# A change to a kernel

A Trainium2 kernel in Tile. Each change is traced through the code before it is run; then its result is given, and at the end why.

## The inputs

From the reference program:

~~~python
D_MODEL = 1024
BATCH = 1
SEQ = 256
DEPTH = 2
GRID_W = 64
CTX_LEN = 256
EPS = 1e-6
CHUNK = 64
F32 = jnp.float32
NA_HEAD_DIM = 64
NA_WIDTH = D_MODEL // 2
NA_HEADS = NA_WIDTH // NA_HEAD_DIM
WIN_ROWS = 8
WIN_COLS = 16
COL_BLOCK = 16
HG_WIDTH = D_MODEL // 2
HG_HEAD_DIM = 128
HG_HEADS = HG_WIDTH // HG_HEAD_DIM
EVEN_IN = 3 * NA_WIDTH + 5 * HG_WIDTH
EVEN_MIX = NA_WIDTH + HG_WIDTH
SSD_INNER = 2 * D_MODEL
SSD_HEAD_DIM = 64
SSD_HEADS = SSD_INNER // SSD_HEAD_DIM
SSD_GROUPS = 4
SSD_STATE = 128
SSD_CONV = 3
SSD_XBC = SSD_INNER + 2 * SSD_GROUPS * SSD_STATE
SSD_IN = SSD_INNER + SSD_XBC + 2 * SSD_HEADS
D_FF = ((8 * D_MODEL // 3 + 127) // 128) * 128
FFN_CONV = 3
N_EVEN = (DEPTH + 1) // 2
N_ODD = DEPTH // 2
kernel_name = 'hybrid_natten_hgrn2_ssd_prefix_dit'
~~~

The reference program's inputs, by name, type and shape:

~~~text
x: float32 [1, 256, 1024]
c: float32 [1, 1024]
ctx: float32 [1, 256, 1024]
c_ctx: float32 [1024]
w_mod: float32 [2, 1024, 6144]
b_mod: float32 [2, 6144]
norm_mix: float32 [2, 1024]
norm_ffn: float32 [2, 1024]
ffn_w_up: float32 [2, 1024, 5632]
ffn_conv_w: float32 [2, 3, 2816]
ffn_conv_b: float32 [2, 2816]
ffn_w_down: float32 [2, 2816, 1024]
hy_w_in: float32 [1, 1024, 4096]
hy_w_out: float32 [1, 1024, 1024]
na_q_gain: float32 [1, 64]
na_k_gain: float32 [1, 64]
na_rpb: float32 [1, 8, 15, 31]
hg_out_gain: float32 [1, 128]
hg_lb_fwd: float32 [3, 512]
hg_lb_bwd: float32 [3, 512]
ssd_w_in: float32 [1, 1024, 5184]
ssd_conv_w: float32 [1, 3, 3072]
ssd_conv_b: float32 [1, 3072]
ssd_dt_bias_fwd: float32 [1, 32]
ssd_dt_bias_bwd: float32 [1, 32]
ssd_a_log_fwd: float32 [1, 32]
ssd_a_log_bwd: float32 [1, 32]
ssd_d: float32 [1, 32]
ssd_norm_gain: float32 [1, 2048]
ssd_w_out: float32 [1, 2048, 1024]
~~~

## The kernel

This version passes the check below. Parts that the changes do not touch are left out, as marked.

~~~python
from contextlib import ExitStack, nullcontext
import numpy as np
import concourse.bass as bass
import concourse.tile as tile
from concourse import mybir
F32 = mybir.dt.float32
F32R = mybir.dt.float32r
I32 = mybir.dt.int32
U8 = mybir.dt.uint8
AF = mybir.ActivationFunctionType
ALU = mybir.AluOpType
AX = mybir.AxisListType
P = 128
T = 512
S = 256
NK = 8
D_FF = 2816
NFF = D_FF // P
FF_CHUNKS = ((0, 8), (8, 7), (15, 7))
EPS = 1e-6
NEG = -1e30
STREAMS = (0, 1)
BATCH = 4
def cust(ap, off, dims):
    return bass.AP(tensor=ap.tensor, offset=ap.offset + off,
                   ap=[list(ap.ap[0])] + [list(d) for d in dims])
def mod_cols(g, kt):
    if g == 0:
        return kt, 8 + kt
    if g == 2:
        return 24 + kt, 32 + kt
    i = (16 if kt < 4 else 40) + 2 * (kt % 4)
    return i, i + 1
class Net:
    def __init__(self, tc, ctx, ins, out):
        self.tc, self.nc, self.ctx, self.i, self.out = tc, tc.nc, ctx, ins, out
        nc = self.nc
        pool = lambda name, bufs, **kw: ctx.enter_context(tc.tile_pool(name=name, bufs=bufs, **kw))
# ... lines 39 to 46 left out
        def load(name, shape, dt=F32, eng=None):
            t = c.tile(shape, dt, name=f"c_{name}")
            (eng or nc.scalar).dma_start(t, ins[name])
            return t
        self.cc = load("cc", [P, NK, 2], eng=nc.sync)
        self.ident = load("ident", [P, P])
        self.gains = load("gains", [P, 4, NK])
        self.bmod = load("bmod", [P, 2, 48])
        self.h = self.main.tile([P, NK, T], F32, name="h")
        self.ones = c.tile([P, P], F32, name="ones")
        nc.vector.memset(self.ones, 1.0)
        self.eps = c.tile([P, 1], F32, name="eps")
        nc.vector.memset(self.eps, EPS)
        self.c15 = c.tile([P, 1], F32, name="c15")
        nc.vector.memset(self.c15, 1.5)
        self.modT = c.tile([P, 2, 48, 2], F32, name="modT")
        self.A = c.tile([P, 2, 2, NK, 2], F32, name="A")
        self.pending, self.loaded, self.open = [], [], None
        s = c.tile([P, NK, 38], F32, name="silu_c")
# ... lines 66 to 69 left out
    def load_params(self):
        self.small = self.load("small", [P, 32])
        self.fconv = self.load("fconv", [P, 2, NFF, 4])
        self.sconv = self.load("sconv", [P, 24, 4])
    def act_set(self, n, after):
        with self.tc.issue_after(after.ins):
            self.nc.scalar.add_instruction(mybir.InstLoadActFuncSet(
                name=self.nc.get_next_instruction_name(), act_func_set_id=n, engine=mybir.EngineType.Activation,
                ins=[], outs=[]))
    def nm(self, s):
        self.n += 1
        return f"{s}_{self.n}"
    def ps_a(self):
        return self.psA.tile([P, T], F32, tag="a", name=self.nm("a"))
    def ps_s(self):
        return self.psS.tile([P, T], F32, tag="s", name=self.nm("s"))
    def ps_b(self, tag="b"):
        if self.ps0:
            return self.ps0.tile([P, T], F32, tag=tag, bufs=2 if tag == "b" else 1, name=self.nm(tag))
        return self.psB.tile([P, T], F32, tag="b", name=self.nm("b"))
    def open_psum(self, start):
        if start:
            self.es0 = ExitStack()
            self.ps0 = self.es0.enter_context(self.tc.tile_pool(name="ps0", bufs=1, space=bass.MemoryType.PSUM))
        else:
            self.es0.close()
            self.ps0 = None
            self.psB = self.ctx.enter_context(self.tc.tile_pool(name="psB", bufs=3, space=bass.MemoryType.PSUM))
    def wsplit(self, src, shape):
        nc = self.nc
        n = shape[1] * shape[2]
        raw = self.w.tile([P, 1024], F32, tag="raw", bufs=4, name=self.nm("raw"))[:, :n]
        nc.sync.dma_start(raw.rearrange("p (a b) -> p a b", a=shape[1]), src)
        hi = self.w.tile([P, 1024], F32R, tag="whi", bufs=4, name=self.nm("whi"))[:, :n]
        lo = self.w.tile([P, 1024], F32R, tag="wlo", bufs=4, name=self.nm("wlo"))[:, :n]
        nc.scalar.copy(hi, raw)
        nc.vector.tensor_tensor(out=lo, in0=raw, in1=hi.bitcast(F32), op=ALU.subtract)
        v = lambda t: t.rearrange("p (a b) -> p a b", a=shape[1])
        return v(hi), v(lo)
    def mm3(self, ps, whi, wlo, xhi, xlo, first, last):
        mm = self.nc.tensor.matmul
        mm(ps, whi, xlo, start=first, stop=False)
        mm(ps, whi, xhi, start=False, stop=False)
        mm(ps, wlo, xhi, start=False, stop=last)
    def proj(self, ps, src, xhi, xlo, k0=0, nk=NK, first=True, last=True, toks=slice(0, T)):
        whi, wlo = self.wsplit(src, [P, nk, P])
        for k in range(nk):
            self.mm3(ps, whi[:, k, :], wlo[:, k, :], xhi[:, k0 + k, toks], xlo[:, k0 + k, toks],
                     first and k == 0, last and k == nk - 1)
    def proj_tm(self, pss, srcs, xhi, xlo, tiles, width):
        kb = 1024 // width
        for b, src in enumerate(srcs):
            whi, wlo = self.wsplit(src, [P, kb, width])
            for kk in range(kb):
                k = b * kb + kk
                for ps, tt in zip(pss, tiles):
                    tok = slice(tt * P, (tt + 1) * P)
                    mm = self.nc.tensor.matmul
                    mm(ps, xhi[:, k, tok], wlo[:, kk, :], start=(k == 0), stop=False)
                    mm(ps, xhi[:, k, tok], whi[:, kk, :], start=False, stop=False)
                    mm(ps, xlo[:, k, tok], whi[:, kk, :], start=False, stop=(k == NK - 1))
    def mod_load(self, l, g, k0, n, m, pool=None, bufs=3):
        w = (pool or self.w).tile([P, NK, 2 * P], F32, tag="wm", bufs=bufs, name=self.nm("wm"))
        self.nc.sync.dma_start(w, self.i["wmod"][l, g, k0 + m])
        return w, l, g, k0, n, m
    def mod_block(self, w, l, g, k0, n, m):
        nc = self.nc
        if m == 0:
            self.mps = self.ps_b("m")
        ps = self.mps
        for k in range(NK):
            j = k % 4
            nc.tensor.matmul(ps[32 * j:32 * j + 32, :2 * P], self.silu_c[:, k, 6 - 2 * m:38 - 2 * m], w[:, k, :],
                             start=(m == 0 and k < 4), stop=(m == n - 1 and k >= 4))
        if m < n - 1:
            return None
        rows = self.w.tile([P, 2 * P], F32, tag="mrow", bufs=1, name=self.nm("mrow"))
        nc.vector.tensor_copy(rows, ps[:, :2 * P])
        return ps, rows, l, g, k0, n
    def mod_finish(self, ps, rows, l, g, k0, n):
# ... lines 150 to 154 left out
        res = self.w.tile([P, 2, 8], F32, tag="mres", bufs=2, name=self.nm("mres"))[:, :, :2 * n]
        nc.vector.tensor_reduce(out=res, in_=cust(ps, 2 * P, [[P, 2], [1, 2 * n], [32, 4]]), axis=AX.X, op=ALU.add)
        dst = cust(self.modT[:, l, i0, :], 0, [[2 * dc, 2], [2 * dm, n], [1, 2]])
        bias = cust(self.bmod[:, l, i0:i0 + 1], 0, [[dc, 2], [dm, n], [0, 2]])
# ... lines 159 to 164 left out
    def queue(self, l, groups, size):
        self.pending += [(l, g, k0, size, m) for g in groups for k0 in range(0, NK, size) for m in range(size)]
        self.fetch()
    def fetch(self):
        while self.pending and len(self.loaded) < 3:
            self.loaded.append(self.mod_load(*self.pending.pop(0)))
    def flush(self):
        if self.open:
            self.mod_finish(*self.open)
            self.open = None
    def bg(self, n=1, after=None):
        for _ in range(n):
            self.flush()
            if self.loaded:
                with self.tc.issue_after(after.ins) if after else nullcontext():
                    self.open = self.mod_block(*self.loaded.pop(0))
                self.fetch()
    def mod_now(self, *a):
        self.mod_finish(*self.mod_block(*self.mod_load(*a)))
    def mod(self, l, chunk, k, s):
        return self.modT[:, l, chunk * 8 + k, s:s + 1]
    def rsqrt(self, out, ps, n):
        self.nc.scalar.activation(out, ps, AF.Ln, bias=self.eps, scale=1.0 / n)
        self.nc.scalar.activation(out, out, AF.Exp, scale=-0.5)
    def rsqrt_few(self, y, x, n, pool):
        nc = self.nc
        c = y.shape[-1]
        v, t = (pool.tile([P, 4], F32, tag=g, bufs=1, name=self.nm(g))[:, :c] for g in ("rsv", "rst"))
        nc.vector.tensor_scalar(out=v, in0=x, scalar1=1.0 / n, scalar2=EPS, op0=ALU.mult, op1=ALU.add)
        yi = y.bitcast(I32)
        nc.vector.tensor_scalar(out=yi, in0=v.bitcast(I32), scalar1=1, scalar2=None, op0=ALU.logical_shift_right)
        nc.vector.tensor_scalar(out=yi, in0=yi, scalar1=-1.0, scalar2=float(0x5F3759DF), op0=ALU.mult, op1=ALU.add)
        for _ in range(3):
            nc.vector.tensor_tensor(out=t, in0=y, in1=y, op=ALU.mult)
            nc.vector.scalar_tensor_tensor(out=t, in0=t, scalar=-0.5, in1=v, op0=ALU.mult, op1=ALU.mult)
            nc.vector.scalar_tensor_tensor(out=y, in0=t, scalar=1.5, in1=y, op0=ALU.add, op1=ALU.mult)
    def sumsq(self, k, tok):
        nc = self.nc
        n = tok.stop - tok.start
        if k == 0:
            self.acc = self.w.tile([P, T], F32, tag="nacc", bufs=1, name=self.nm("nacc"))[:, :n]
            nc.scalar.activation(self.acc, self.h[:, k, tok], AF.Square)
            return
        sq = self.w.tile([P, T], F32, tag="nsq", bufs=1, name=self.nm("nsq"))[:, :n]
        nc.scalar.activation(sq, self.h[:, k, tok], AF.Square)
        nc.vector.tensor_tensor(out=self.acc, in0=self.acc, in1=sq, op=ALU.add)
    def norm_r(self, n, meanwhile=None):
        nc = self.nc
        nt = n // P
        ps = self.ps_b()
        for b in range(nt):
            last = nc.tensor.matmul(ps[:, b:b + 1], self.acc[:, b * P:(b + 1) * P], self.ones[:, 0:1], start=True, stop=True)
        if meanwhile:
            meanwhile(last)
        r = self.w.tile([P, 4], F32, tag="nr", bufs=1, name=self.nm("nr"))[:, :nt]
        self.rsqrt_few(r, ps[:, :nt], 1024, self.w)
        pr = self.ps_b()[:, :n]
        for b in range(nt):
            nc.tensor.matmul(pr[:, b * P:(b + 1) * P], r[:, b:b + 1].to_broadcast([P, P]), self.ident, start=True, stop=True)
        return pr
    def first_norm(self, p):
        nc = self.nc
        ps = self.ps_b()
        tile_ = lambda tag, bufs: p.tile([P, T], F32, tag=tag, bufs=bufs, name=self.nm(tag))
        acc = None
        for k in range(NK):
            if k % 2 == 0:
                nc.sync.dma_start(self.h[:, k:k + 2], self.i["xT"][:, k:k + 2])
            sq = tile_("fsq", 4)
            if k == NK - 1:
                nc.vector.tensor_tensor(out=sq, in0=self.h[:, k], in1=self.h[:, k], op=ALU.mult)
            else:
                last = nc.scalar.activation(sq, self.h[:, k], AF.Square)
            if 3 <= k < 6:
                nc.vector.tensor_tensor(out=sq, in0=sq, in1=acc, op=ALU.add)
            acc = sq
            if not 2 <= k < 5:
                nc.tensor.matmul(ps, self.ones, sq, start=(k == 0), stop=(k == NK - 1))
        self.act_set(6, last)
        r, t = tile_("fr", 1), tile_("ft", 1)
        self.rsqrt(r, ps, 1024)
        nc.scalar.activation(t, r, AF.Square)
        nc.vector.scalar_tensor_tensor(out=t, in0=ps, scalar=1024 * EPS, in1=t, op0=ALU.add, op1=ALU.mult)
        nc.scalar.activation(t, t, AF.Identity, scale=-0.5 / 1024, bias=self.c15)
        nc.vector.tensor_tensor(out=r, in0=r, in1=t, op=ALU.mult)
        return r
    def norm_u(self, l, which, k, r, xhi, xlo, streams, pool, balance=True):
        nc = self.nc
        lo_t = streams[0] * S
        toks = slice(lo_t, (streams[-1] + 1) * S)
        n = toks.stop - toks.start
        t = pool.tile([P, T], F32, tag="nt", bufs=2, name=self.nm("nt"))[:, :n]
        if balance:
            nc.vector.tensor_tensor(out=t, in0=self.h[:, k, toks], in1=r, op=ALU.mult)
        for s in streams:
            tok, rel = slice(s * S, (s + 1) * S), slice(s * S - lo_t, s * S - lo_t + S)
            a, sh = self.A[:, l, which, k, s:s + 1], self.mod(l, (0, 3)[which], k, s)
            if balance:
                nc.scalar.activation(t[:, rel], t[:, rel], AF.Identity, bias=sh, scale=a)
                continue
            nc.vector.scalar_tensor_tensor(out=t[:, rel], in0=self.h[:, k, tok], scalar=a, in1=r[:, rel],
                                           op0=ALU.mult, op1=ALU.mult)
            u = nc.scalar.activation(xhi[:, k, tok], t[:, rel], AF.Identity, bias=sh)
            nc.vector.scalar_tensor_tensor(out=xlo[:, k, tok], in0=t[:, rel], scalar=sh, in1=xhi[:, k, tok].bitcast(F32),
                                           op0=ALU.add, op1=ALU.subtract)
        return self.split_to(xhi[:, k, toks], xlo[:, k, toks], t) if balance else u
    def norm_mod(self, l, which, xhi, xlo, streams, pool):
        self.bg(2)
        r = self.norm_r(S * len(streams), lambda i: self.bg(2, i))
        for k in range(NK):
            self.norm_u(l, which, k, r, xhi, xlo, streams, pool, False)
    def residual(self, l, chunk, n, ps, streams, final=False):
        for s in streams:
            off = s * S if len(streams) == 2 else 0
            self.nc.vector.scalar_tensor_tensor(
                out=self.h[:, n, s * S:(s + 1) * S], in0=ps[:, off:off + S], scalar=self.mod(l, chunk, n, s),
                in1=self.h[:, n, s * S:(s + 1) * S], op0=ALU.mult, op1=ALU.add)
        if final:
            self.sumsq(n, slice(streams[0] * S, (streams[-1] + 1) * S))
    def split_to(self, hi, lo, src):
        c = self.nc.scalar.copy(hi, src)
        self.nc.vector.tensor_tensor(out=lo, in0=src, in1=hi.bitcast(F32), op=ALU.subtract)
        return c
    def conv3(self, out, ps, cw, nseq):
        nc = self.nc
        nc.scalar.activation(out, ps, AF.Identity, bias=cw[:, 3:4], scale=cw[:, 1:2])
        o = out.rearrange("p (s t) -> p s t", s=nseq)
        a = ps.rearrange("p (s t) -> p s t", s=nseq)
        nc.vector.scalar_tensor_tensor(out=o[:, :, 1:], in0=a[:, :, :S - 1], scalar=cw[:, 0:1], in1=o[:, :, 1:],
                                       op0=ALU.mult, op1=ALU.add)
        nc.vector.scalar_tensor_tensor(out=o[:, :, :S - 1], in0=a[:, :, 1:], scalar=cw[:, 2:3],
                                       in1=o[:, :, :S - 1], op0=ALU.mult, op1=ALU.add)
    def ffn(self, l, streams, xhi, xlo, last):
        nc, tc = self.nc, self.tc
        n = S * len(streams)
        toks = slice(streams[0] * S, (streams[-1] + 1) * S)
        with tc.tile_pool(name=f"ffn{l}", bufs=1) as p:
            self.norm_mod(l, 1, xhi, xlo, streams, p)
            for c, (f0, nf) in enumerate(FF_CHUNKS):
                hh = p.tile([P, NK, n], F32R, tag="hh", name=self.nm("hh"))
                hl = p.tile([P, NK, n], F32R, tag="hl", name=self.nm("hl"))
                for j in range(nf):
                    f = f0 + j
                    pa, pv = self.ps_a()[:, :n], self.ps_s()[:, :n]
                    self.proj(pa, self.i["wup"][l, f], xhi, xlo, toks=toks)
                    self.proj(pv, self.i["wup"][l, NFF + f], xhi, xlo, toks=toks)
                    if not last and f % 2 == 1 and f < 8:
                        self.bg()
                    if f == (1 if last else 9):
                        self.flush()
                    t = p.tile([P, n], F32, tag="t", bufs=2, name=self.nm("t"))
                    self.conv3(t, pa, self.fconv[:, l, f, :], len(streams))
                    nc.scalar.activation(t, t, AF.Gelu_apprx_tanh)
                    nc.vector.tensor_tensor(out=t, in0=t, in1=pv, op=ALU.mult)
                    self.split_to(hh[:, j, :], hl[:, j, :], t)
                for m in range(NK):
                    ps = self.ps_a()[:, :n]
                    self.proj(ps, self.i["wdn"][l, m, :, f0:f0 + nf], hh, hl, nk=nf, toks=slice(0, n))
                    self.residual(l, 5, m, ps, streams, not last and c == len(FF_CHUNKS) - 1)
                    if last and c == len(FF_CHUNKS) - 1:
                        nc.scalar.dma_start(self.out[:, m, :], self.h[:, m, S:T])
    def hgrn_consts(self, p):
        nc = self.nc
        x = p.tile([P, 2, 3, 4], F32, name="lbx")
        nc.scalar.dma_start(x, self.i["hg_lb"])
        m = p.tile([P, 2, 4], F32, name="lbm")
        nc.vector.tensor_tensor(out=m, in0=x[:, :, 0], in1=x[:, :, 1], op=ALU.max)
        nc.vector.tensor_tensor(out=m, in0=m, in1=x[:, :, 2], op=ALU.max)
        nc.vector.tensor_tensor(out=x, in0=x, in1=m.unsqueeze(2).to_broadcast([P, 2, 3, 4]), op=ALU.subtract)
        nc.scalar.activation(x, x, AF.Exp)
        o = p.tile([P, 2, 4], F32, name="lbo")
        lb = p.tile([P, 2, 4], F32, name="lb")
        nc.vector.tensor_tensor(out=o, in0=x[:, :, 1], in1=x[:, :, 2], op=ALU.add)
        nc.vector.tensor_tensor(out=m, in0=o, in1=x[:, :, 0], op=ALU.add)
        nc.vector.reciprocal(m, m)
        nc.vector.tensor_tensor(out=lb, in0=x[:, :, 0], in1=m, op=ALU.mult)
        nc.vector.tensor_tensor(out=o, in0=o, in1=m, op=ALU.mult)
        return lb, o
    def hgrn_pair(self, pr, xhi, xlo, p, lb, om, first=None):
        nc = self.nc
        win = self.i["win0"]
        W2 = 2 * T
        q, gate = self.h[:, 2 * pr:2 * pr + 2], self.h[:, 4 + 2 * pr:6 + 2 * pr]
        Q = p.tile([P, 2, 2, T], F32, tag="Q", bufs=2, name=self.nm("Q"))
        K = p.tile([P, 2, 2, T], F32, tag="K", bufs=2, name=self.nm("K"))
        f = p.tile([P, 2, 2, T], F32, tag="f", bufs=1, name=self.nm("f"))
        v = p.tile([P, 4, 2, P], F32, tag="v", bufs=2, name=self.nm("v"))
# ... lines 352 to 375 left out
        pv = [(self.ps_a() if b < 3 else self.ps_s())[:, 0:256] for b in range(4)]
        self.proj_tm(pv, [self.i["wi0"][pr, b] for b in range(2)], xhi, xlo, range(4), 256)
        self.bg(2)
        for tt in range(4):
            nc.scalar.copy(v[:, tt].rearrange("p a b -> p (a b)"), pv[tt])
        att = p.tile([P, 2, 2, 2, S], F32, tag="att", bufs=1, name=self.nm("att"))
        attc = p.tile([P, 8, 32], F32, tag="attc", bufs=1, name=self.nm("attc"))
# ... lines 383 to 392 left out
        for m in (0, 1, 2, 4, 8, 16, 32, 64):
            lev = m.bit_length()
            if m < 32:
                kc = p.tile([P, 2, T], F32, tag="kc", bufs=2, name=self.nm("kc"))
# ... lines 397 to 446 left out
        for hh in range(2):
# ... lines 448 to 454 left out
        for hh in range(2):
# ... lines 456 to 461 left out
        kT = p.tile([P, 2, 2, 2, P], F32, tag="kT", bufs=1, name=self.nm("kT"))
        Sx = p.tile([P, 2, 2, P], F32, tag="Sx", bufs=1, name=self.nm("Sx"))
# ... lines 464 to 476 left out
        for hh in range(2):
            ps = self.ps_b()
            for st in STREAMS:
# ... lines 480 to 483 left out
                if st == 1:
                    for d in (0, 1):
                        nc.tensor.matmul(o, Sx[:, d, hh], Q[:, 1 - d, hh, S:T], start=False, stop=(d == 1))
            y = self.h[:, 4 + 2 * pr + hh]
            sq = p.tile([P, T], F32, tag="sq", bufs=2, name=self.nm("sq"))
            last = nc.scalar.activation(sq, ps, AF.Square)
            if hh == 0:
                self.act_set(6, last)
# ... lines 492 to 497 left out
    def attention(self, xhi, xlo, mhi, mlo, p):
        nc = self.nc
        win = self.i["win0"]
        va = p.tile([P, 4, T], F32, name="va")
        pv = [self.ps_a() if b < 3 else self.ps_s() for b in range(4)]
        self.proj_tm(pv, [self.i["wv0"][b] for b in range(4)], xhi, xlo, range(4), 512)
        self.bg(3)
        for tt in range(4):
            last = nc.scalar.copy(va[:, tt], pv[tt])
        self.act_set(6, last)
        def heads(i):
            qs = p.tile([P, 2, T], F32R, tag="qs", bufs=2, name=self.nm("qs"))
            ks = p.tile([P, 2, T], F32R, tag="ks", bufs=2, name=self.nm("ks"))
            kl = p.tile([P, T], F32R, tag="kl", bufs=2, name=self.nm("kl"))
            for dst, base, col in ((qs, 0, 0), (ks, 4, 1)):
# ... lines 513 to 515 left out
                sq = p.tile([P, T], F32, tag="sq", bufs=2, name=self.nm("sq"))
# ... lines 517 to 520 left out
                t = p.tile([P, T], F32, tag="rt", bufs=2, name=self.nm("rt"))
# ... lines 522 to 536 left out
        def mix(i, qs, ks, kl):
            for st in (0, 1):
# ... lines 539 to 541 left out
                for e in range(2):
                    hd, rows = 2 * i + e, slice(64 * e, 64 * e + 64)
                    pT = p.tile([P, 4, S], F32, tag="pT", bufs=3, name=self.nm("pT"))
                    pTs.append(pT)
                    for qt in range(2):
# ... lines 547 to 550 left out
                        if st == 1:
                            bias = p.tile([P, S], F32, tag="bias", bufs=3, name=self.nm("bias"))
                            nc.sync.dma_start(bias, self.i["bias"][hd, qt])
                            nc.vector.tensor_tensor(out=ps[:, S:], in0=ps[:, S:], in1=bias, op=ALU.add)
                        sm = p.tile([P, 4], F32, tag="sm", bufs=4, name=self.nm("sm"))
                        nc.vector.tensor_reduce(out=sm[:, 0:1], in_=ps, axis=AX.X, op=ALU.max, negate=True)
                        pr = p.tile([P, T], F32, tag="pr", bufs=3, name=self.nm("pr"))[:, :w]
# ... lines 558 to 576 left out
    def hybrid(self, xhi, xlo):
        nc, tc = self.nc, self.tc
        with ExitStack() as es:
            p0 = es.enter_context(tc.tile_pool(name="hy0", bufs=1))
            self.open_psum(True)
            first = [self.ps_a() if n < 3 else self.ps_s() for n in range(5)]
            with tc.tile_pool(name="nm0", bufs=1) as p:
# ... lines 584 to 588 left out
                for k in range(NK):
# ... lines 590 to 593 left out
                    u = self.norm_u(0, 0, k, r, xhi, xlo, STREAMS, p, False)
                    last = u if k == 2 else last
                    for n in range(7):
                        self.mm3(first[n], whi[:, n], wlo[:, n], xhi[:, k], xlo[:, k], k == 0, k == NK - 1)
            with tc.issue_after(last.ins):
                self.load_params()
                self.masks = p0.tile([P, 5, 32], U8, name="masks")
                self.id32 = p0.tile([P, 32], F32, name="id32")
                nc.scalar.dma_start(self.id32, self.i["id32"])
                self.blk2 = p0.tile([P, P], F32, name="blk2")
                nc.scalar.dma_start(self.blk2, self.i["blk2"])
                with tc.tile_pool(name="mkw", bufs=1) as p:
                    mf = p.tile([P, 5, 32], F32, name="mf")
# ... lines 607 to 609 left out
            self.qkg = p0.tile([P, 2], F32, name="qkg")
# ... lines 611 to 613 left out
            with tc.tile_pool(name="hg", bufs=1) as p:
                for pr in range(2):
                    self.hgrn_pair(pr, xhi, xlo, p, lb, om, first if pr == 0 else None)
            p = es.enter_context(tc.tile_pool(name="na", bufs=1))
            mhi = p.tile([P, 4, T], F32R, name="mhi")
            mlo = p.tile([P, 4, T], F32R, name="mlo")
# ... lines 620 to 626 left out
            for n in range(NK):
                ps = self.ps_a()
                whi, wlo = self.wsplit(self.i["wo0"][n], [P, NK, P])
                for c, k in enumerate((4, 5, 6, 7, 0, 1, 2, 3)):
                    hi, lo = (xhi, xlo) if k >= 4 else (mhi, mlo)
                    self.mm3(ps, whi[:, k], wlo[:, k], hi[:, k], lo[:, k], c == 0, c == 7)
                self.residual(0, 2, n, ps, STREAMS, True)
    def ssd(self, xhi, xlo):
        nc, tc = self.nc, self.tc
        with ExitStack() as es:
            with tc.tile_pool(name="nm1", bufs=1) as pn:
                self.norm_mod(1, 0, xhi, xlo, STREAMS, pn)
            keep = es.enter_context(tc.tile_pool(name="dec", bufs=1))
            p = es.enter_context(tc.tile_pool(name="ssd", bufs=1))
            dec, sums = self.ssd_decays(xhi, xlo, keep, p)
            yhi = p.tile([P, 16, S], F32R, name="yhi")
            ylo = p.tile([P, 16, S], F32R, name="ylo")
            for g in range(4):
                self.ssd_group(g, xhi, xlo, p, dec, yhi, ylo, sums if g == 0 else None)
                self.bg(1)
            self.flush()
            acc = {}
            for n, b in [(n, b) for b in (0, 1) for n in range(5)] + [(n, b) for n in range(5, NK) for b in (0, 1)]:
                if b == 0:
                    acc[n] = (self.ps_s() if n in (3, 4) else self.ps_a())[:, :S]
                self.proj(acc[n], self.i["wo1"][n, b], yhi, ylo, k0=8 * b, first=(b == 0), last=(b == 1),
                          toks=slice(0, S))
                if b == 1:
                    self.residual(1, 2, n, acc[n], (1,), True)
    def ssd_decays(self, xhi, xlo, keep_pool, p):
        nc = self.nc
        d = {}
        keep = lambda name, shape, dt=F32: keep_pool.tile(shape, dt, name=name)
        d["cbc"] = nc.dram_tensor("cum_scratch", [2, 2, 32, P], F32, kind="Internal").ap()
# ... lines 661 to 669 left out
        t1, t2 = (p.tile([P, 8, P], F32, tag=g, bufs=1, name=self.nm(g)) for g in ("bcF", "bcB"))
        t3 = p.tile([P, 2, 8, 64], F32, tag="ys", bufs=1, name=self.nm("ys"))
        t4 = p.tile([P, 8, 64], F32, tag="wx", bufs=2, name=self.nm("wx"))
# ... lines 673 to 675 left out
        MID_F, MID_B, LE, GE, GT, LT = range(6)
        ps = self.ps_a()
        self.proj(ps, self.i["wdt"], xhi, xlo)
        self.bg(2)
        bias, alog = self.small[:, 3:4], self.small[:, 4:5]
        ab, e, l, t = (t3[:, i // 2, 4 * (i % 2):4 * (i % 2) + 4].rearrange("p a b -> p (a b)") for i in range(4))
        rl, ll = (t4[:, 4 * i:4 * i + 4].rearrange("p a b -> p (a b)") for i in range(2))
        for st in STREAMS:
# ... lines 684 to 686 left out
        nc.scalar.activation(e, ab, AF.Exp, scale=-1.0)
        av = keep("av", [P, 1])
        nc.scalar.activation(av, alog, AF.Exp)
        nc.scalar.activation(l, e, AF.Ln, bias=1.0)
        ts = nc.vector.tensor_scalar
        tt = nc.vector.tensor_tensor
        ts(out=t, in0=e, scalar1=-0.25, scalar2=1.0 / 3, op0=ALU.mult, op1=ALU.add)
        tt(out=t, in0=t, in1=e, op=ALU.mult)
# ... lines 695 to 699 left out
        tt(out=l, in0=l, in1=rl, op=ALU.add)
        ts(out=ll, in0=l, scalar1=av, scalar2=-1.0, op0=ALU.mult, op1=ALU.mult)
        def sums():
            pt = self.ps_b()
            for i, src in enumerate((l, ll)):
# ... lines 705 to 749 left out
            for dr in (0, 1):
                tt(out=d["wc"][:, dr], in0=d["wc"][:, dr], in1=tok[:, 0, :, 0, dr], op=ALU.mult)
            nc.vector.tensor_copy(d["dtB"], tok[:, 0, :, 1, 1])
        return d, sums
    def ssd_group(self, g, xhi, xlo, p, d, yhi, ylo, before=None):
        nc = self.nc
        win = self.i["win1"]
        mm = nc.tensor.matmul
        tt = nc.vector.tensor_tensor
        tl = lambda shape, tag, bufs=1: p.tile(shape, F32, tag=tag, bufs=bufs, name=self.nm(tag))
        hs = slice(g * 8, g * 8 + 8)
        xt = tl([P, 4, 4, P], "xt")
        Bt = tl([P, 4, P], "Bt")
        BT = tl([P, T], "BT")
        CT = tl([P, S], "CT")
        for i in range(6):
            idx = (16 + g, 20 + g, *(4 * g + c for c in range(4)))[i]
            n, toks = (S, slice(S, T)) if i == 1 else (T, slice(0, T))
            ps = self.ps_a()[:, :n]
            self.proj(ps, win[idx], xhi, xlo, toks=toks)
            dst = (BT, CT)[i] if i < 2 else tl([P, T], "xf", 2)
            self.conv3(dst, ps, self.sconv[:, idx, :], n // S)
            nc.scalar.activation(dst, dst, AF.Silu)
# ... lines 773 to 778 left out
        if before:
            before()
            self.bg(2)
        pz = [self.ps_s() for _ in range(2)]
        self.proj_tm(pz, [self.i["wz1"][g, b] for b in range(4)], xhi, xlo, (2, 3), 512)
        z = [self.h[:, 2 * b:2 * b + 2, 0:S] for b in (0, 1)]
        for b in (0, 1):
            nc.scalar.activation(z[b], pz[b].rearrange("p (a c) -> p a c", a=2), AF.Silu)
        bc_p = lambda a: a.unsqueeze(2).to_broadcast([P, 8, 64])
        xv = lambda b: xt[:, b].rearrange("p i c -> p (i c)").rearrange("p (h e) -> p h e", h=8)
        Sc, Sn = tl([P, 2, 8, 64], "Sc"), tl([P, 2, 8, 64], "Sn")
        for dr in (0, 1):
# ... lines 791 to 806 left out
        nc.vector.tensor_copy(cb.rearrange("p a b -> p (a b)"), pcb[:, :S])
        sm = tl([P, 4], "sm", 2)
        ys = tl([P, 2, 8, 64], "ys")
        for b in (0, 1):
# ... lines 811 to 823 left out
            tt(out=bcF, in0=bcF, in1=cb[:, b].unsqueeze(1).to_broadcast([P, 8, P]), op=ALU.mult)
            st = ((Sc, Sn), (Sn, Sc))[b]
            y, y2 = ys[:, b], tl([P, 8, 64], "wx", 2)
            v3 = lambda a: a.rearrange("p (h e) -> p h e", h=8)
            tt(out=y, in0=xv(2 + b), in1=bc_p(coef), op=ALU.mult)
            for dr in (0, 1):
                pq = self.ps_b()
                mm(pq, CT[:, b * P:(b + 1) * P], st[dr][:, dr].rearrange("p h e -> p (h e)"), start=True, stop=True)
                tt(out=y2, in0=v3(pq), in1=bc_p(d["expc"][:, dr, b, hs]), op=ALU.mult)
# ... lines 833 to 836 left out
            tt(out=y, in0=y, in1=v3(py), op=ALU.add)
            yf = y.rearrange("p h e -> p (h e)")
            y2d = yf.rearrange("p (a c) -> p a c", a=2)
# ... lines 840 to 843 left out
        for b in (0, 1):
            yf = ys[:, b].rearrange("p h e -> p (h e)")
            nc.vector.tensor_scalar(out=yf, in0=yf, scalar1=rr[:, b:b + 1], scalar2=None, op0=ALU.mult)
            pt = self.ps_b()
            for c in range(4):
                nc.tensor.transpose(pt[:, c * P:(c + 1) * P], yf[:, c * P:(c + 1) * P], self.ident)
# ... lines 850 to 856 left out
    def run(self):
        xhi = self.main.tile([P, NK, T], F32R, name="xhi")
        xlo = self.main.tile([P, NK, T], F32R, name="xlo")
        self.hybrid(xhi, xlo)
        self.ffn(0, STREAMS, xhi, xlo, False)
        self.ssd(xhi, xlo)
        self.ffn(1, (1,), xhi, xlo, True)
# ... lines 864 to 878 left out
def _bias_index():
    q = np.arange(S)
    r, c = q // 64, q % 64
    dr = r[None, :] - r[:, None] + 7
    dc = c[None, :] - c[:, None] + 15
    start = np.clip(c - 8, 0, 48)[:, None]
    inside = (c[None, :] >= start) & (c[None, :] < start + 16)
    return np.where(inside, dr * 31 + np.clip(dc, 0, 30), 15 * 31)
# ... lines 887 to 928 left out
def kernel(**inputs):
# ... lines 930 to 934 left out
    ins = {k: nc.dram_tensor(f"in_{k}", v.shape, mybir.dt.from_np(v.dtype), kind="ExternalInput").ap()
           for k, v in arrays.items()}
    out = nc.dram_tensor("out_h", (P, NK, S), F32, kind="ExternalOutput").ap()
# ... lines 938 to 943 left out
~~~

## The check

Each version is built for the chip and then run in the instruction-level simulator with its race detector on. The run must end, and the outputs must be finite and agree with the reference within bounds. A version can fail by a data race, a semaphore race, a deadlock, NaN or inf, wrong values, a read of memory that it has not written, or a refusal by the build. The simulator fills memory that was never written with NaN and refuses most reads of bytes that still belong to an earlier tile. Tile gives a tile its slot at its first write; tiles of one tag take their slots in the order in which the code first writes them, while other ready work may be reordered; a deadlock over slots is found when the kernel is built.

## Change 1, to the kernel above

~~~diff
--- before.py
+++ after.py
@@ -200,27 +200,27 @@
             nc.vector.scalar_tensor_tensor(out=y, in0=t, scalar=1.5, in1=y, op0=ALU.add, op1=ALU.mult)
     def sumsq(self, k, tok):
         nc = self.nc
-        n = tok.stop - tok.start
         if k == 0:
-            self.acc = self.w.tile([P, T], F32, tag="nacc", bufs=1, name=self.nm("nacc"))[:, :n]
-            nc.scalar.activation(self.acc, self.h[:, k, tok], AF.Square)
+            self.acc = self.w.tile([P, T], F32, tag="nacc", bufs=1, name=self.nm("nacc"))
+            nc.scalar.activation(self.acc[:, tok], self.h[:, k, tok], AF.Square)
             return
-        sq = self.w.tile([P, T], F32, tag="nsq", bufs=1, name=self.nm("nsq"))[:, :n]
+        sq = self.w.tile([P, T], F32, tag="nsq", bufs=2, name=self.nm("nsq"))[:, tok]
         nc.scalar.activation(sq, self.h[:, k, tok], AF.Square)
-        nc.vector.tensor_tensor(out=self.acc, in0=self.acc, in1=sq, op=ALU.add)
-    def norm_r(self, n, meanwhile=None):
-        nc = self.nc
-        nt = n // P
+        nc.vector.tensor_tensor(out=self.acc[:, tok], in0=self.acc[:, tok], in1=sq, op=ALU.add)
+    def norm_r(self, st, meanwhile=None):
+        nc = self.nc
         ps = self.ps_b()
-        for b in range(nt):
-            last = nc.tensor.matmul(ps[:, b:b + 1], self.acc[:, b * P:(b + 1) * P], self.ones[:, 0:1], start=True, stop=True)
+        for b in range(2):
+            t0 = st * S + b * P
+            last = nc.tensor.matmul(ps[:, b:b + 1], self.acc[:, t0:t0 + P], self.ones[:, 0:1], start=True, stop=True)
         if meanwhile:
             meanwhile(last)
-        r = self.w.tile([P, 4], F32, tag="nr", bufs=1, name=self.nm("nr"))[:, :nt]
-        self.rsqrt_few(r, ps[:, :nt], 1024, self.w)
-        pr = self.ps_b()[:, :n]
-        for b in range(nt):
-            nc.tensor.matmul(pr[:, b * P:(b + 1) * P], r[:, b:b + 1].to_broadcast([P, P]), self.ident, start=True, stop=True)
+        r = self.w.tile([P, 4], F32, tag="nr", bufs=2, name=self.nm("nr"))[:, :2]
+        self.rsqrt_few(r, ps[:, :2], 1024, self.w)
+        pr = self.ps_b()
+        for b in range(2):
+            nc.tensor.matmul(pr[:, st * S + b * P:st * S + (b + 1) * P], r[:, b:b + 1].to_broadcast([P, P]), self.ident,
+                             start=True, stop=True)
         return pr
     def first_norm(self, p):
         nc = self.nc
@@ -248,39 +248,56 @@
         nc.scalar.activation(t, t, AF.Identity, scale=-0.5 / 1024, bias=self.c15)
         nc.vector.tensor_tensor(out=r, in0=r, in1=t, op=ALU.mult)
         return r
-    def norm_u(self, l, which, k, r, xhi, xlo, streams, pool, balance=True):
-        nc = self.nc
-        lo_t = streams[0] * S
-        toks = slice(lo_t, (streams[-1] + 1) * S)
-        n = toks.stop - toks.start
-        t = pool.tile([P, T], F32, tag="nt", bufs=2, name=self.nm("nt"))[:, :n]
-        if balance:
-            nc.vector.tensor_tensor(out=t, in0=self.h[:, k, toks], in1=r, op=ALU.mult)
+    def norm_u(self, l, which, k, r, xhi, xlo, streams=STREAMS):
+        nc = self.nc
+        t = self.w.tile([P, T], F32, tag="nsq", bufs=2, name=self.nm("nt"))
         for s in streams:
-            tok, rel = slice(s * S, (s + 1) * S), slice(s * S - lo_t, s * S - lo_t + S)
+            tok = slice(s * S, (s + 1) * S)
             a, sh = self.A[:, l, which, k, s:s + 1], self.mod(l, (0, 3)[which], k, s)
-            if balance:
-                nc.scalar.activation(t[:, rel], t[:, rel], AF.Identity, bias=sh, scale=a)
-                continue
-            nc.vector.scalar_tensor_tensor(out=t[:, rel], in0=self.h[:, k, tok], scalar=a, in1=r[:, rel],
+            nc.vector.scalar_tensor_tensor(out=t[:, tok], in0=self.h[:, k, tok], scalar=a, in1=r[:, tok],
                                            op0=ALU.mult, op1=ALU.mult)
-            u = nc.scalar.activation(xhi[:, k, tok], t[:, rel], AF.Identity, bias=sh)
-            nc.vector.scalar_tensor_tensor(out=xlo[:, k, tok], in0=t[:, rel], scalar=sh, in1=xhi[:, k, tok].bitcast(F32),
+            u = nc.scalar.activation(xhi[:, k, tok], t[:, tok], AF.Identity, bias=sh)
+            nc.vector.scalar_tensor_tensor(out=xlo[:, k, tok], in0=t[:, tok], scalar=sh, in1=xhi[:, k, tok].bitcast(F32),
                                            op0=ALU.add, op1=ALU.subtract)
-        return self.split_to(xhi[:, k, toks], xlo[:, k, toks], t) if balance else u
-    def norm_mod(self, l, which, xhi, xlo, streams, pool):
-        self.bg(2)
-        r = self.norm_r(S * len(streams), lambda i: self.bg(2, i))
+        return u
+    def norm_mod(self, l, which, xhi, xlo, st, meanwhile=None):
+        r = self.norm_r(st, meanwhile)
         for k in range(NK):
-            self.norm_u(l, which, k, r, xhi, xlo, streams, pool, False)
-    def residual(self, l, chunk, n, ps, streams, final=False):
+            self.norm_u(l, which, k, r, xhi, xlo, (st,))
+    def proj_by_stream(self, pss, srcs, xs, after=None):
+        ws = [self.wsplit(src, [P, src.shape[1], P]) for src in srcs]
+        for s in STREAMS:
+            tok = slice(s * S, (s + 1) * S)
+            for ps, (whi, wlo) in zip(pss, ws):
+                order = [(k, *xs(k)) for k in range(whi.shape[1])]
+                order.sort(key=lambda o: -o[3])
+                for c, (k, hi, lo, _) in enumerate(order):
+                    self.mm3(ps[:, tok], whi[:, k], wlo[:, k], hi[:, tok], lo[:, tok], c == 0, c == len(order) - 1)
+            if after:
+                after(s)
+    def residual(self, l, chunk, n, ps, streams):
         for s in streams:
             off = s * S if len(streams) == 2 else 0
             self.nc.vector.scalar_tensor_tensor(
                 out=self.h[:, n, s * S:(s + 1) * S], in0=ps[:, off:off + S], scalar=self.mod(l, chunk, n, s),
                 in1=self.h[:, n, s * S:(s + 1) * S], op0=ALU.mult, op1=ALU.add)
-        if final:
-            self.sumsq(n, slice(streams[0] * S, (streams[-1] + 1) * S))
+    def out_tiles(self, l, chunk, srcs, xs, which, xhi, xlo):
+        for n in range(NK - 3):
+            ps = self.ps_a()
+            whi, wlo = self.wsplit(srcs[n], [P, srcs[n].shape[1], P])
+            order = [(k, *xs(k)) for k in range(whi.shape[1])]
+            order.sort(key=lambda o: -o[3])
+            for c, (k, hi, lo, _) in enumerate(order):
+                self.mm3(ps, whi[:, k], wlo[:, k], hi, lo, c == 0, c == len(order) - 1)
+            self.residual(l, chunk, n, ps, STREAMS)
+            self.sumsq(n, slice(0, T))
+        pss = [self.ps_a() for _ in range(3)]
+        def after(s):
+            for n, ps in zip(range(NK - 3, NK), pss):
+                self.residual(l, chunk, n, ps[:, s * S:(s + 1) * S], (s,))
+                self.sumsq(n, slice(s * S, (s + 1) * S))
+            self.norm_mod(*which, xhi, xlo, s)
+        self.proj_by_stream(pss, srcs[NK - 3:], xs, after)
     def split_to(self, hi, lo, src):
         c = self.nc.scalar.copy(hi, src)
         self.nc.vector.tensor_tensor(out=lo, in0=src, in1=hi.bitcast(F32), op=ALU.subtract)
@@ -298,29 +315,40 @@
         nc, tc = self.nc, self.tc
         n = S * len(streams)
         toks = slice(streams[0] * S, (streams[-1] + 1) * S)
+        up = lambda f, v: self.i["wup"][l, v * NFF + f]
         with tc.tile_pool(name=f"ffn{l}", bufs=1) as p:
-            self.norm_mod(l, 1, xhi, xlo, streams, p)
+            made = {}
+            if not last:
+                for f, v in ((0, 0), (0, 1), (1, 0)):
+                    made[f, v] = self.ps_s() if v else self.ps_a()
+                self.proj_by_stream(list(made.values()), [up(*i) for i in made], lambda k: (xhi[:, k], xlo[:, k], 0))
             for c, (f0, nf) in enumerate(FF_CHUNKS):
                 hh = p.tile([P, NK, n], F32R, tag="hh", name=self.nm("hh"))
                 hl = p.tile([P, NK, n], F32R, tag="hl", name=self.nm("hl"))
                 for j in range(nf):
                     f = f0 + j
-                    pa, pv = self.ps_a()[:, :n], self.ps_s()[:, :n]
-                    self.proj(pa, self.i["wup"][l, f], xhi, xlo, toks=toks)
-                    self.proj(pv, self.i["wup"][l, NFF + f], xhi, xlo, toks=toks)
-                    if not last and f % 2 == 1 and f < 8:
+                    for v in (0, 1):
+                        if (f, v) not in made:
+                            made[f, v] = (self.ps_s() if v else self.ps_a())[:, :n]
+                            self.proj(made[f, v], up(f, v), xhi, xlo, toks=toks)
+                    pa, pv = made[f, 0], made[f, 1]
+                    if not last and f % 2 == 1:
                         self.bg()
-                    if f == (1 if last else 9):
+                    if f == (1 if last else 17):
                         self.flush()
                     t = p.tile([P, n], F32, tag="t", bufs=2, name=self.nm("t"))
                     self.conv3(t, pa, self.fconv[:, l, f, :], len(streams))
                     nc.scalar.activation(t, t, AF.Gelu_apprx_tanh)
                     nc.vector.tensor_tensor(out=t, in0=t, in1=pv, op=ALU.mult)
                     self.split_to(hh[:, j, :], hl[:, j, :], t)
+                down = [self.i["wdn"][l, m, :, f0:f0 + nf] for m in range(NK)]
+                if not last and c == len(FF_CHUNKS) - 1:
+                    self.out_tiles(l, 5, down, lambda k: (hh[:, k], hl[:, k], 0), (1, 0), xhi, xlo)
+                    continue
                 for m in range(NK):
                     ps = self.ps_a()[:, :n]
-                    self.proj(ps, self.i["wdn"][l, m, :, f0:f0 + nf], hh, hl, nk=nf, toks=slice(0, n))
-                    self.residual(l, 5, m, ps, streams, not last and c == len(FF_CHUNKS) - 1)
+                    self.proj(ps, down[m], hh, hl, nk=nf, toks=slice(0, n))
+                    self.residual(l, 5, m, ps, streams)
                     if last and c == len(FF_CHUNKS) - 1:
                         nc.scalar.dma_start(self.out[:, m, :], self.h[:, m, S:T])
     def hgrn_consts(self, p):
@@ -485,7 +513,7 @@
                     for d in (0, 1):
                         nc.tensor.matmul(o, Sx[:, d, hh], Q[:, 1 - d, hh, S:T], start=False, stop=(d == 1))
             y = self.h[:, 4 + 2 * pr + hh]
-            sq = p.tile([P, T], F32, tag="sq", bufs=2, name=self.nm("sq"))
+            sq = self.w.tile([P, T], F32, tag="nsq", bufs=2, name=self.nm("sq"))
             last = nc.scalar.activation(sq, ps, AF.Square)
             if hh == 0:
                 self.act_set(6, last)
@@ -591,7 +619,7 @@
                     for a in mods[:2] if k == 0 else mods[k + 1:k + 2]:
                         self.open = self.mod_block(*self.mod_load(*a, p, 5))
                         self.flush()
-                    u = self.norm_u(0, 0, k, r, xhi, xlo, STREAMS, p, False)
+                    u = self.norm_u(0, 0, k, r, xhi, xlo)
                     last = u if k == 2 else last
                     for n in range(7):
                         self.mm3(first[n], whi[:, n], wlo[:, n], xhi[:, k], xlo[:, k], k == 0, k == NK - 1)
@@ -624,25 +652,19 @@
             self.bg(16)
             self.flush()
             self.queue(1, (0, 2, 1), BATCH)
-            for n in range(NK):
-                ps = self.ps_a()
-                whi, wlo = self.wsplit(self.i["wo0"][n], [P, NK, P])
-                for c, k in enumerate((4, 5, 6, 7, 0, 1, 2, 3)):
-                    hi, lo = (xhi, xlo) if k >= 4 else (mhi, mlo)
-                    self.mm3(ps, whi[:, k], wlo[:, k], hi[:, k], lo[:, k], c == 0, c == 7)
-                self.residual(0, 2, n, ps, STREAMS, True)
+            xs = lambda k: (xhi[:, k], xlo[:, k], 1) if k >= 4 else (mhi[:, k], mlo[:, k], 0)
+            self.out_tiles(0, 2, [self.i["wo0"][n] for n in range(NK)], xs, (0, 1), xhi, xlo)
     def ssd(self, xhi, xlo):
         nc, tc = self.nc, self.tc
         with ExitStack() as es:
-            with tc.tile_pool(name="nm1", bufs=1) as pn:
-                self.norm_mod(1, 0, xhi, xlo, STREAMS, pn)
             keep = es.enter_context(tc.tile_pool(name="dec", bufs=1))
             p = es.enter_context(tc.tile_pool(name="ssd", bufs=1))
-            dec, sums = self.ssd_decays(xhi, xlo, keep, p)
+            dec, sums, made = self.ssd_decays(xhi, xlo, keep, p)
             yhi = p.tile([P, 16, S], F32R, name="yhi")
             ylo = p.tile([P, 16, S], F32R, name="ylo")
             for g in range(4):
-                self.ssd_group(g, xhi, xlo, p, dec, yhi, ylo, sums if g == 0 else None)
+                self.ssd_group(g, xhi, xlo, p, dec, yhi, ylo, made, sums if g == 0 else None)
+                made = {}
                 self.bg(1)
             self.flush()
             acc = {}
@@ -652,7 +674,10 @@
                 self.proj(acc[n], self.i["wo1"][n, b], yhi, ylo, k0=8 * b, first=(b == 0), last=(b == 1),
                           toks=slice(0, S))
                 if b == 1:
-                    self.residual(1, 2, n, acc[n], (1,), True)
+                    self.residual(1, 2, n, acc[n], (1,))
+                    self.sumsq(n, slice(S, T))
+            self.bg(2)
+            self.norm_mod(1, 1, xhi, xlo, 1, lambda i: self.bg(2, i))
     def ssd_decays(self, xhi, xlo, keep_pool, p):
         nc = self.nc
         d = {}
@@ -668,17 +693,17 @@
         nc.scalar.dma_start(d["dskip"], self.i["ssd_d"].to_broadcast([P, 32]))
         d["maskL"] = keep("maskL", [P, P], U8)
         t1, t2 = (p.tile([P, 8, P], F32, tag=g, bufs=1, name=self.nm(g)) for g in ("bcF", "bcB"))
-        t3 = p.tile([P, 2, 8, 64], F32, tag="ys", bufs=1, name=self.nm("ys"))
         t4 = p.tile([P, 8, 64], F32, tag="wx", bufs=2, name=self.nm("wx"))
         tri = t2[:, 0:6]
         nc.scalar.dma_start(tri, self.i["tri"])
         nc.vector.tensor_copy(d["maskL"], tri[:, 4, :].bitcast(F32))
         MID_F, MID_B, LE, GE, GT, LT = range(6)
-        ps = self.ps_a()
-        self.proj(ps, self.i["wdt"], xhi, xlo)
+        pss = [self.ps_a() for _ in range(3)]
+        self.proj_by_stream(pss, [self.i["wdt"], self.i["win1"][16], self.i["win1"][0]], lambda k: (xhi[:, k], xlo[:, k], 0))
+        ps = pss[0]
         self.bg(2)
         bias, alog = self.small[:, 3:4], self.small[:, 4:5]
-        ab, e, l, t = (t3[:, i // 2, 4 * (i % 2):4 * (i % 2) + 4].rearrange("p a b -> p (a b)") for i in range(4))
+        ab, e, l, t = (self.h[:, 4 + i, 0:S] for i in range(4))
         rl, ll = (t4[:, 4 * i:4 * i + 4].rearrange("p a b -> p (a b)") for i in range(2))
         for st in STREAMS:
             r, x = slice(64 * st, 64 * st + 64), ps[64 * st:64 * st + 64, st * S:(st + 1) * S]
@@ -750,8 +775,8 @@
             for dr in (0, 1):
                 tt(out=d["wc"][:, dr], in0=d["wc"][:, dr], in1=tok[:, 0, :, 0, dr], op=ALU.mult)
             nc.vector.tensor_copy(d["dtB"], tok[:, 0, :, 1, 1])
-        return d, sums
-    def ssd_group(self, g, xhi, xlo, p, d, yhi, ylo, before=None):
+        return d, sums, {0: pss[1], 2: pss[2]}
+    def ssd_group(self, g, xhi, xlo, p, d, yhi, ylo, made, before=None):
         nc = self.nc
         win = self.i["win1"]
         mm = nc.tensor.matmul
@@ -765,8 +790,10 @@
         for i in range(6):
             idx = (16 + g, 20 + g, *(4 * g + c for c in range(4)))[i]
             n, toks = (S, slice(S, T)) if i == 1 else (T, slice(0, T))
-            ps = self.ps_a()[:, :n]
-            self.proj(ps, win[idx], xhi, xlo, toks=toks)
+            ps = made.get(i)
+            if ps is None:
+                ps = self.ps_a()[:, :n]
+                self.proj(ps, win[idx], xhi, xlo, toks=toks)
             dst = (BT, CT)[i] if i < 2 else tl([P, T], "xf", 2)
             self.conv3(dst, ps, self.sconv[:, idx, :], n // S)
             nc.scalar.activation(dst, dst, AF.Silu)
@@ -806,7 +833,6 @@
             mm(pcb[:, b * P:(b + 1) * P], BT[:, S + b * P:S + (b + 1) * P], CT[:, b * P:(b + 1) * P], start=True, stop=True)
         nc.vector.tensor_copy(cb.rearrange("p a b -> p (a b)"), pcb[:, :S])
         sm = tl([P, 4], "sm", 2)
-        ys = tl([P, 2, 8, 64], "ys")
         for b in (0, 1):
             dg = tl([P, P], "dg")
             nc.vector.scalar_tensor_tensor(out=dg, in0=cb[:, b], scalar=1.0, in1=self.ident, op0=ALU.mult,
@@ -823,30 +849,31 @@
             nc.scalar.activation(bcF, bcF, AF.Exp)
             tt(out=bcF, in0=bcF, in1=cb[:, b].unsqueeze(1).to_broadcast([P, 8, P]), op=ALU.mult)
             st = ((Sc, Sn), (Sn, Sc))[b]
-            y, y2 = ys[:, b], tl([P, 8, 64], "wx", 2)
-            v3 = lambda a: a.rearrange("p (h e) -> p h e", h=8)
-            tt(out=y, in0=xv(2 + b), in1=bc_p(coef), op=ALU.mult)
+            y2d = self.h[:, 4 + 2 * b:6 + 2 * b, 0:S]
+            y = y2d.rearrange("p a (h e) -> p a h e", h=4)
+            y2 = tl([P, 2, 4, 64], "wx", 2)
+            v4 = lambda a: a.rearrange("p (a h e) -> p a h e", a=2, h=4)
+            bc4 = lambda a: a.rearrange("p (a h) -> p a h", a=2).unsqueeze(3).to_broadcast([P, 2, 4, 64])
+            tt(out=y, in0=v4(xt[:, 2 + b].rearrange("p i c -> p (i c)")), in1=bc4(coef), op=ALU.mult)
             for dr in (0, 1):
                 pq = self.ps_b()
                 mm(pq, CT[:, b * P:(b + 1) * P], st[dr][:, dr].rearrange("p h e -> p (h e)"), start=True, stop=True)
-                tt(out=y2, in0=v3(pq), in1=bc_p(d["expc"][:, dr, b, hs]), op=ALU.mult)
+                tt(out=y2, in0=v4(pq), in1=bc4(d["expc"][:, dr, b, hs]), op=ALU.mult)
                 tt(out=y, in0=y, in1=y2, op=ALU.add)
             py = self.ps_b()
             for h in range(8):
                 mm(py[:, h * 64:(h + 1) * 64], bcF[:, h], xv(2 + b)[:, h], start=True, stop=True)
-            tt(out=y, in0=y, in1=v3(py), op=ALU.add)
-            yf = y.rearrange("p h e -> p (h e)")
-            y2d = yf.rearrange("p (a c) -> p a c", a=2)
+            tt(out=y, in0=y, in1=v4(py), op=ALU.add)
             tt(out=y2d, in0=y2d, in1=z[b], op=ALU.mult)
             nc.scalar.activation(z[b], y2d, AF.Square, accum_out=sm[:, 1 + b:2 + b])
         rr = tl([P, 2], "rr", 2)
         self.rsqrt_few(rr, sm[:, 1:3], 512, p)
         for b in (0, 1):
-            yf = ys[:, b].rearrange("p h e -> p (h e)")
+            yf = self.h[:, 4 + 2 * b:6 + 2 * b, 0:S]
             nc.vector.tensor_scalar(out=yf, in0=yf, scalar1=rr[:, b:b + 1], scalar2=None, op0=ALU.mult)
             pt = self.ps_b()
             for c in range(4):
-                nc.tensor.transpose(pt[:, c * P:(c + 1) * P], yf[:, c * P:(c + 1) * P], self.ident)
+                nc.tensor.transpose(pt[:, c * P:(c + 1) * P], yf[:, c // 2, c % 2 * P:c % 2 * P + P], self.ident)
             for c in range(4):
                 k = 4 * g + c
                 ng = self.small[:, 8 + k:9 + k]
~~~

### Trace

1. The hunks, in order.
   - `sumsq`/`norm_r`: `acc` takes absolute token columns; tag `nsq` goes to 2 bufs, `nr` to 2; `norm_r` takes one stream `st`.
   - `norm_u`/`norm_mod`: the temporary is now in `self.w`, tag `nsq`; `norm_mod` loses its leading `bg(2)`, and its background work becomes optional (`meanwhile`).
   - `proj_by_stream`, `out_tiles`: new; up to three PSUM banks are filled by halves `ps[:, tok]`; `residual` loses `final`.
   - `ffn`: `made` holds early projections; `bg()` on every odd `f`; flush at 17; the last chunk goes through `out_tiles`.
   - `hgrn_pair`: `sq` moves to `self.w`, tag `nsq`. `hybrid`: `wo0` goes through `out_tiles`.
   - `ssd`, `ssd_decays`: pool `nm1` is gone; norm (1,1) moves to the end of `ssd`; scratch moves into `self.h[:, 4:8, 0:S]`; two projections of group 0 are made early, beside `wdt`.
   - `ssd_group`: `made` is used, and `ys` is replaced by `self.h[:, 4:8, 0:S]`.

2. `acc` columns. For `out_tiles`, n=0 writes `self.acc[:, 0:512]`, n=1..4 add over 512, and n=5..7 add over 0:256 in `after(0)` and 256:512 in `after(1)`. `norm_r(0)` reads columns 0:128 and 128:256; `norm_r(1)` reads 256:384 and 384:512. In `ssd`, `sumsq(n, slice(S, T))` writes 256:512 and `norm_r(1)` reads just those. Each new `sq` is written at `[:, tok]` and read there. The ranges agree.

3. `pr` and `r`. `pr[:, st * S + b * P:...]` fills one half of a fresh bank; `norm_u` for `(st,)` reads `r[:, tok]` in the same half. `rsqrt_few` writes y before reading it. Closed by matching indices.

4. Does the second half's `start` in `proj_by_stream` spoil the first? Stream 0 finishes all k for all three banks before stream 1 begins. The Trainium skill (PSUM) says that a first matmul clears the bank's written-bits, not its data; the finished half of 256 columns stays. In `out_tiles` the DVE reads that half before stream 1's matmuls write the same bank, and Tile serializes same-bank pairs of two engines. In `ffn` and `ssd_decays` the readers come after both halves. No conflict.

5. Does normalizing stream 0 overwrite operands of stream 1? `after(0)` writes `xhi[:, k, 0:256]`; stream 1 of `wo0` reads `xhi[:, 4..7, 256:512]`. The earlier five tiles read all columns, but are traced earlier, so the write waits on them. In ffn 0 the operands are `hh`, `hl`. Disjoint or ordered.

6. Slots. `first` in `hybrid` shows three `a` and two `s` tiles live together. `ffn` holds a, s, a; at f=0 the first two are consumed, and f=1 takes a new s. `ssd_decays` holds three a tiles; the first is consumed before group i=1 takes another. `wsplit` has 4 slots against 3 live. No cycle appears there.

7. `h` as scratch. Layer 1 updates only stream 1 (`residual(1, 2, n, acc[n], (1,))`) and the output reads `S:T`. Stream 0 of `h` was last needed by norm (1,0), traced at the end of ffn 0. `l` lies in `h[:, 6, 0:S]` and is read by `sums`, called by `before()` before group 0 writes `y2d`. `ab`, `e`, `l`, `t` are each [P, 256], as the old slices of 4 by 64 were. `z` uses tiles 0..3, `y2d` 4..7. Disjoint.

8. The removed `bg` calls. `self.queue(1, (0, 2, 1), BATCH)` makes 3 × 2 × 4 = 24 blocks in six batches: g0 k0=0, g0 k0=4, g2 k0=0, g2 k0=4, g1 k0=0, g1 k0=4. `mod_block` returns None until `m == n - 1`, so `mod_finish` runs only after a batch's fourth block. `fetch` tops `loaded` up but performs no blocks.
   Before the change: norm in ffn 0 gives 4, f=1,3,5,7 give 4, norm in ssd gives 4, decays 2, after `before()` 2, groups 4: 20 blocks by the `self.flush()` that precedes `acc = {}`; then 4 in the last norm: 24. Exactly the queue.

9. After the change. In ffn 0, f runs 0..21, and `f % 2 == 1` holds for 1,3,...,21: 11 blocks. The calls from `out_tiles` pass no `meanwhile`, so 0. Decays give 2 (13), after `before()` 2 (15), groups 1 each (19).
   Batch 2 ends with block 8 at f=15, and the `bg` at f=17 finishes it, so group 0 is ready for norm (1,0). Batch 4 ends at block 16 (group 0 of ssd) and is finished by the next `bg`; norm (1,1) is served.
   Batch 5 needs blocks 17..20. Block 19 (m=2) is the last before `self.flush()`, and there `self.open` is None, so the flush does nothing.

10. Which columns does batch 5 supply? It is g=1, k0=0. `mod_cols` gives i = 16 + 2·kt for kt=0..3, so columns 16..23, which is chunk 2. The next loop runs `self.residual(1, 2, n, acc[n], (1,))`, whose scalar is `modT[:, 1, 16 + n, 1:2]`. The `bg(2)` that performs block 20 is after that loop in the program, and its second turn does the flush. Tile orders by traced accesses, so these reads precede the writer, and it cannot be moved ahead of them. `modT` has no printed fill before it. The read at n=0 takes bytes of its own tile that nothing has written.

11. Does another batch remain short? After `bg(2)` (21) and `bg(2, i)` (23), batch 6 stands at m=2. ffn 1 calls no `bg`, since `not last` is false; its `flush` at f=1 finds `open` None. Block 24 never runs, so columns 40..47 (chunk 5 of layer 1) are never written, yet `residual(1, 5, ...)` reads them.

12. Limits. Several lines of `ssd_group` and of `sums` are left out; the printed calls alone account for the original 24 exactly. An unseen `bg` there is not assumed. SBUF totals cannot be formed: `nsq` adds 2 KiB, while the `nt` pools, `ys` and the `sq` of `hg` shrink.

13. Weighing. Two faults come from the same count, 23 blocks against 24. The first met is the gate of the ssd residual, read before batch 5 completes, on every schedule; the second is the missing batch 6. The build has no evident reason to refuse. The forecast is a read of `modT` columns not yet written.

Verdict before the run: it reads memory that it has not written, or goes out of bounds (chance of passing: 8 in 100).

### Result

The version read memory that it had not written, or went out of bounds.

~~~text
RuntimeError: Attempt to read data for sbuf tensor modT_85 (id: 14) accessed memory that's uninitialized
~~~

## Trying a fix

Steps 9 to 11 found this fault: the message's uninitialized `modT_85` fits the 19 blocks before `acc = {}`, where batch 5 needs 20. One `bg(1)` ahead of that flush supplies block 20 and, with the four later turns, also block 24; the residual scalars stay unchanged.

~~~diff
--- before.py
+++ after.py
@@ -667,4 +667,5 @@
                 made = {}
                 self.bg(1)
+            self.bg(1)
             self.flush()
             acc = {}
~~~

Block 20 has m=3, so the following flush writes columns 16..23 before `residual(1, 2, ...)` reads them. The last four turns then perform 21 to 24, and the flush at f=1 of ffn 1 writes 40..47. No new tile kind or larger buffer count appears; one `mps` tile is held at a time, as before. What remains is a fault in the final norm or ffn 1 that the stopped run hid. Chance of passing: 87 in 100.

The patched version passed the check.

The pass confirms that one more block ahead of the flush closes the count; the patched version was not run on a chip. The patch cures the fault: batches 5 and 6 are now written before their readers. It keeps the whole change, and places block 20 before the output projections of `ssd`. By the count, a second turn at f=21 in `ffn` would perform block 12 there and also bring the total before that flush to 20 (not run).

## Why change 1 failed

The rule that decides is the code's own: `mod_block` returns None while `m < n - 1`, so a batch reaches `modT` only after its fourth block and the flush that follows. Before the change, the turns in the two norms and at four values of `f` protected the residual, because they brought the count exactly to the end of a batch. By the code, a chip would be harmed too: the residual would use whatever bytes lie there (not run).

The trace in hindsight. The forecast was right, with the real cause. Steps 8 to 10 decided it, and the recount agrees. Step 11's second fault holds in the failing version; the patched version does not have it, since the added block lets batch 6 finish as well. The failure speaks against the unseen `bg` of step 12, since one more block before the flush would have completed batch 5, and the pass shows that one added call was enough. It also shows, in the simulator, that slots, the `h` scratch and the split banks raised no failure. That the residual was the reader that tripped first stays likely, since the message names only the tensor.

To carry over. When a change moves or drops calls that advance queued background work, recount the calls up to every reader of its results, including whether the last block of each batch and its flush come before that reader.
